# Start-up path of the first normalised row: the sample tile's load, square sum and normalisation done in two column halves

A Trainium2 kernel in raw Bass, reviewed for correctness before it was run.

## The reference

~~~python
import jax, jax.numpy as jnp
from jax import lax
import numpy as np
D_MODEL = 1024
BATCH = 1
SEQ = 512
DEPTH = 2
DEC_BATCH = 8
DEC_SEQ = 16
PAST_LEN = 256
CHUNK = 64
MIX_WIDTH = D_MODEL
RET_WIDTH = MIX_WIDTH // 2
CONV_WIDTH = MIX_WIDTH - RET_WIDTH
N_RET_HEADS = 4
RET_HEAD_DIM = RET_WIDTH // N_RET_HEADS
CONV_K = 3
D_FF = 4 * D_MODEL
ROPE_BASE = 10000.0
RMS_EPS = 1e-6
GN_EPS = 1e-5
IN_COLS = 4 * RET_WIDTH + 3 * CONV_WIDTH
SPLITS = [RET_WIDTH, 2 * RET_WIDTH, 3 * RET_WIDTH, 4 * RET_WIDTH,
          4 * RET_WIDTH + CONV_WIDTH, 4 * RET_WIDTH + 2 * CONV_WIDTH]
kernel_name = "hymba_retention_shortconv_stream_step"
def rms_norm(x, w):
    xf = x.astype(jnp.float32)
    y = xf * lax.rsqrt(jnp.mean(xf * xf, axis=-1, keepdims=True) + RMS_EPS)
    return (y * w.astype(jnp.float32)).astype(x.dtype)
def retention_log_decay():
    return jnp.log(1.0 - jnp.exp2(-5.0 - jnp.arange(N_RET_HEADS, dtype=jnp.float32)))
def rope(x, pos):
    half = RET_HEAD_DIM // 2
    inv = ROPE_BASE ** (-jnp.arange(half, dtype=jnp.float32) / half)
    ang = pos.astype(jnp.float32)[:, None] * inv[None, :]
    cos = jnp.cos(ang)[None, :, None, :]
    sin = jnp.sin(ang)[None, :, None, :]
    x1, x2 = x[..., :half], x[..., half:]
    return jnp.concatenate([x1 * cos - x2 * sin, x1 * sin + x2 * cos], axis=-1)
def retention_chunkwise(q, k, v, r0, chunk):
    b, l, h, d = q.shape
    nc = l // chunk
    def to_chunks(t):
        return t.reshape(b, nc, chunk, h, d).transpose(1, 0, 3, 2, 4)
    lg = retention_log_decay()
    idx = jnp.arange(chunk, dtype=jnp.float32)
    diff = idx[:, None] - idx[None, :]
    causal = diff >= 0
    dmat = jnp.where(causal[None], jnp.exp(jnp.where(causal, diff, 0.0)[None] * lg[:, None, None]), 0.0)
    q_dec = jnp.exp((idx[None, :] + 1.0) * lg[:, None])
    k_dec = jnp.exp((chunk - 1.0 - idx[None, :]) * lg[:, None])
    chunk_dec = jnp.exp(chunk * lg)
    def step(r, qkv):
        qc, kc, vc = qkv
        s = jnp.einsum('bhnd,bhmd->bhnm', qc, kc) * dmat[None]
        o = (jnp.einsum('bhnm,bhmv->bhnv', s, vc)
             + jnp.einsum('bhnd,bhdv->bhnv', qc * q_dec[None, :, :, None], r))
        r = (r * chunk_dec[None, :, None, None]
             + jnp.einsum('bhmd,bhmv->bhdv', kc * k_dec[None, :, :, None], vc))
        return r, o
    r_final, o = lax.scan(step, r0, (to_chunks(q), to_chunks(k), to_chunks(v)))
    o = o.transpose(1, 0, 3, 2, 4).reshape(b, l, h, d)
    return o, r_final
def hybrid_layer(x, pos, r0, conv_buf, chunk, ln1_w, w_in, conv_w, ret_norm_w, w_out,
                 ln2_w, w_up, w_down):
    b, l, _ = x.shape
    n = rms_norm(x, ln1_w)
    proj = n @ w_in
    q, k, v, g, gate_b, gate_c, hc = jnp.split(proj, SPLITS, axis=-1)
    shp = (b, l, N_RET_HEADS, RET_HEAD_DIM)
    qf = rope(q.reshape(shp).astype(jnp.float32), pos)
    kf = rope(k.reshape(shp).astype(jnp.float32), pos) * (RET_HEAD_DIM ** -0.5)
    vf = v.reshape(shp).astype(jnp.float32)
    o, r_new = retention_chunkwise(qf, kf, vf, r0.astype(jnp.float32), chunk)
    mu = jnp.mean(o, axis=-1, keepdims=True)
    oc = o - mu
    o = oc * lax.rsqrt(jnp.mean(oc * oc, axis=-1, keepdims=True) + GN_EPS)
    o = o.reshape(b, l, RET_WIDTH) * ret_norm_w.astype(jnp.float32)
    ret_out = (jax.nn.silu(g.astype(jnp.float32)) * o).astype(x.dtype)
    u = gate_c * hc
    padded = jnp.concatenate([conv_buf.astype(u.dtype), u], axis=1)
    z = padded[:, 0:l] * conv_w[:, 0]
    for j in range(1, CONV_K):
        z = z + padded[:, j:j + l] * conv_w[:, j]
    conv_out = gate_b * z
    new_buf = padded[:, l:]
    x = x + jnp.concatenate([ret_out, conv_out], axis=-1) @ w_out
    h2 = rms_norm(x, ln2_w)
    x = x + jnp.square(jax.nn.relu(h2 @ w_up)) @ w_down
    return x, r_new, new_buf
def setup_inputs(seed: int = 0) -> dict:
    key = jax.random.key(seed)
    ks = jax.random.split(key, 13)
    f32 = jnp.float32
    nrm = jax.random.normal
    return {
        "x_prompt": nrm(ks[0], (BATCH, SEQ, D_MODEL), f32),
        "x_sample": nrm(ks[1], (DEC_BATCH, DEC_SEQ, D_MODEL), f32),
        "state_ret": 0.1 * nrm(ks[2], (DEPTH, DEC_BATCH, N_RET_HEADS, RET_HEAD_DIM, RET_HEAD_DIM), f32),
        "state_conv": nrm(ks[3], (DEPTH, DEC_BATCH, CONV_K - 1, CONV_WIDTH), f32),
        "ln1_w": 1.0 + 0.02 * nrm(ks[4], (DEPTH, D_MODEL), f32),
        "w_in": nrm(ks[5], (DEPTH, D_MODEL, IN_COLS), f32) * D_MODEL ** -0.5,
        "conv_w": nrm(ks[6], (DEPTH, CONV_WIDTH, CONV_K), f32) * CONV_K ** -0.5,
        "ret_norm_w": 1.0 + 0.02 * nrm(ks[7], (DEPTH, RET_WIDTH), f32),
        "w_out": nrm(ks[8], (DEPTH, MIX_WIDTH, D_MODEL), f32) * MIX_WIDTH ** -0.5,
        "ln2_w": 1.0 + 0.02 * nrm(ks[9], (DEPTH, D_MODEL), f32),
        "w_mlp_up": nrm(ks[10], (DEPTH, D_MODEL, D_FF), f32) * D_MODEL ** -0.5,
        "w_mlp_down": nrm(ks[11], (DEPTH, D_FF, D_MODEL), f32) * D_FF ** -0.5,
        "ln_f_w": 1.0 + 0.02 * nrm(ks[12], (D_MODEL,), f32),
    }
def reference(x_prompt, x_sample, state_ret, state_conv, ln1_w, w_in, conv_w, ret_norm_w,
              w_out, ln2_w, w_mlp_up, w_mlp_down, ln_f_w):
    b_p, l_p, _ = x_prompt.shape
    b_s, l_s, _ = x_sample.shape
    pos_p = jnp.arange(l_p)
    pos_s = PAST_LEN + jnp.arange(l_s)
    chunk_p = min(CHUNK, l_p)
    chunk_s = l_s
    xp, xs = x_prompt, x_sample
    ret_p, conv_p, ret_s, conv_s = [], [], [], []
    for i in range(DEPTH):
        r0_p = jnp.zeros((b_p, N_RET_HEADS, RET_HEAD_DIM, RET_HEAD_DIM), jnp.float32)
        buf0_p = jnp.zeros((b_p, CONV_K - 1, CONV_WIDTH), x_prompt.dtype)
        xp, rp, bp = hybrid_layer(xp, pos_p, r0_p, buf0_p, chunk_p, ln1_w[i], w_in[i], conv_w[i],
                                  ret_norm_w[i], w_out[i], ln2_w[i], w_mlp_up[i], w_mlp_down[i])
        xs, rs, bs = hybrid_layer(xs, pos_s, state_ret[i], state_conv[i], chunk_s, ln1_w[i], w_in[i],
                                  conv_w[i], ret_norm_w[i], w_out[i], ln2_w[i], w_mlp_up[i],
                                  w_mlp_down[i])
        ret_p.append(rp)
        conv_p.append(bp)
        ret_s.append(rs)
        conv_s.append(bs)
    y_prompt = rms_norm(xp, ln_f_w)
    y_sample = rms_norm(xs, ln_f_w)
    new_ret_prompt = jnp.stack(ret_p).astype(state_ret.dtype)
    new_conv_prompt = jnp.stack(conv_p).astype(state_conv.dtype)
    new_ret_sample = jnp.stack(ret_s).astype(state_ret.dtype)
    new_conv_sample = jnp.stack(conv_s).astype(state_conv.dtype)
    return (y_prompt, y_sample, new_ret_prompt, new_conv_prompt, new_ret_sample, new_conv_sample)
_drawn_inputs = setup_inputs
def setup_inputs(seed=0):
    import zlib
    import numpy as np
    out = dict(_drawn_inputs(seed))
    spreads = {}
    factors = {'ret_norm_w': 5.777, 'ln_f_w': 8.339, 'ln2_w': 3.457}
    for name, (base, spread) in spreads.items():
        noise = np.random.default_rng([zlib.crc32(name.encode()), seed]).standard_normal(out[name].shape)
        drawn = base * np.exp(spread * noise) if base else spread * noise
        out[name] = __import__('jax').numpy.asarray(drawn.astype(out[name].dtype))
    for name, factor in factors.items():
        out[name] = (out[name] * factor).astype(out[name].dtype)
    return out
~~~

## The kernel before

This version passed the check below.

Parts that the change does not touch are left out, as marked.

~~~python
import numpy as np
import concourse.bass as bass
from concourse import mybir
from contextlib import ExitStack
DEPTH, D, TOK, SEQ, NB, NS = 2, 1024, 640, 512, 8, 16
P = 128
NT = TOK // P
SAMPLE = NT - 1
KT = D // P
H, HD, RW, CW = 4, 128, 512, 512
FT = CW // P
HALF = TOK // 2
NBLK = 4 * D // 1024
HALF_K = KT // 2
UPAD = SEQ + 2 + NB * (NS + 2)
LN_EPS, GN_EPS = 1e-6, 1e-5
ORDER = [SAMPLE, 0, 1, 2, 3]
MLP_PLACE = {0: 0, 1: 1, SAMPLE: 2, 2: 3, 3: 4}
W_IN_ORDER = [1, 2, 0, 3, 5, 6, 4]
GROUPS = ([("K", p) for p in range(NT)] + [("V", p) for p in range(NT)] + [("Q", p) for p in range(NT)]
          + [("G", t) for t in range(NT)]
          + [(s, ft, h) for s in "CHB" for ft in range(FT) for h in range(2)])
GROUP = {g: n for n, g in enumerate(GROUPS)}
MIX = len(GROUPS)
STAGE_START = [GROUP[x] for x in (("K", 0), ("V", 0), ("Q", 0), ("G", 0), ("C", 0, 0), ("H", 0, 0),
                                  ("B", 0, 0))]
MIX_CHUNKS = len(STAGE_START)
PER_LAYER = MIX
CHUNKS = MIX_CHUNKS
WARMING = 7
PIECES = 4
SCALAR_READS = "VC"
MIX_SCALAR = [n for n, g in enumerate(GROUPS) if g[0] in SCALAR_READS]
MIX_VECTOR = [n for n, g in enumerate(GROUPS) if g[0] not in SCALAR_READS]
SCALAR_PER_LAYER = len(MIX_SCALAR)
VECTOR_PER_LAYER = len(MIX_VECTOR)
# ... lines 37 to 40 left out
PARTS = 2 * CHUNKS + 2 * (PIECES - 1)
TURNS = ([("n1", p, c) for p in range(NT) for c in range(2)] + [("k", p) for p in range(NT)]
         + [("q", p) for p in range(NT)] + [("o", t) for t in range(NT)] + [("past",), ("tail",)]
         + [("n2", p, c) for p in range(NT) for c in range(2)])
TURN = {x: n for n, x in enumerate(TURNS)}
SPLIT_TURNS = [n for n, x in enumerate(TURNS) if x[0] == "n1"
# ... lines 47 to 49 left out
GAPS = {("Q", 2): [("S", 0)],
# ... lines 51 to 55 left out
SMALLS = [s for gap in GAPS.values() for s in gap]
SMALL = {s: n for n, s in enumerate(SMALLS)}
TURN_AFTER = {**{("V", p): [("k", p)] for p in range(NT)},
# ... lines 59 to 62 left out
PRODUCTS = 7
B11, B21, SUM_1112, SUM_111222, SUM_1222, B22, SUM_ALL = range(PRODUCTS)
SAMPLE_PARTS = [1, 0, 2]
SAMPLE_PART = {B11: 0, B21: 1, SUM_1222: 0, B22: 2}
QUADS = 2 * NBLK + 1
OUT = -1
ITEMS = QUADS * PRODUCTS
SLOTS = [(0, 1, 3, 2), (3, 1, 2, 0), (2, 1, 0, 3)]
def slot_of(quad, name):
    return SLOTS[quad % 3][("11", "12", "21", "22").index(name)]
RAW_OF = {B11: "11", B21: "21", SUM_1112: "11", SUM_111222: "11", SUM_1222: "12", B22: "22", SUM_ALL: "11"}
SUMS = [(SUM_1112, 0), (SUM_1112, 1), (SUM_111222, 0), (SUM_111222, 1)]
BY_DMA = (1, SUM_1112)
# ... lines 76 to 96 left out
STEPS = mlp_steps()
STEP = {x: n for n, x in enumerate(STEPS)}
# ... lines 99 to 104 left out
X_ADDS = ([(B11, p) for p in range(2)] + [(B21, "sample")]
# ... lines 106 to 113 left out
COPIES = [(i, h) for i in (B11, SUM_1112, SUM_111222) for h in range(2)]
C_SUMS = [(i, h) for i in (B21, SUM_1222, B22) for h in range(2)]
DIFFS = [SUM_1112, SUM_1222, SUM_111222, B22]
def program(nc, x_p, x_s, state_ret, state_conv, norm_rows, ln2_w, w_in, conv_w, ret_w, w_out, w_up, w_down,
            consts, y_p, y_s, new_ret_p, new_conv_p, new_ret_s, new_conv_s):
    f32, f32r = mybir.dt.float32, mybir.dt.float32r
    ALU, ACT = mybir.AluOpType, mybir.ActivationFunctionType
    gamma = [1.0 - 2.0 ** (-5 - h) for h in range(H)]
    ctx = ExitStack()
    with ctx:
        KB = 1024
# ... lines 125 to 139 left out
        UNIT = 8 * KB
# ... lines 141 to 196 left out
        t_diff, s2_raw = [place(f"s_raw{i}", [P, 4, HALF], f32, a_at + offset)
                          for i, offset in ((SUM_1112, 8 * KB), (SUM_111222, 0))]
        mid_at = [vo_at + 5 * KB, spare_at, ret_at]
        sample_mid = [[place(f"sample_mid{i}_{hl}", [P, 4, P], f32r, mid_at[i] + 2 * KB * n) for n, hl in
                       enumerate(("hi", "lo"))] for i in range(3)]
        norm_row = place("norm_row", [P, D], f32)
        NCONST = consts.shape[1]
        const = place("const", [P, NCONST], f32)
        conv_taps = place("conv_taps", [P, FT, 3], f32)
        sums = place("sums", [P, NT], f32)
        var = place("var", [P, NT], f32)
        rstd = place("rstd", [P, NT], f32)
        group_parts = place("group_parts", [P, H, 6], f32)
        group_mv = place("group_mv", [P, H, 2], f32)
        group_var = place("group_var", [P, H], f32)
        group_rstd = place("group_rstd", [P, H], f32)
        minus_half = place("minus_half", [P, H], f32)
        assert at[0] <= nc.sbuf_usable_end, (at[0], nc.sbuf_usable_end)
        c0 = 0
        identity = const[:, 0:P]
        c0 += P
        cos_sin = const[:, c0:c0 + NT * HD].rearrange("p (t c f) -> p t c f", t=NT, c=2)
        c0 += NT * HD
        mask_p = const[:, c0:c0 + RW]
        mask_s = const[:, c0 + RW:c0 + 2 * RW]
# ... lines 222 to 225 left out
        pair = [ctx.enter_context(nc.psum_tensor(f"pair{i}", [P, 2, 512], f32)) for i in range(4)]
# ... lines 227 to 270 left out
        class Signal:
            def __init__(self, name, per_layer, start=0):
                self.sem, self.per_layer, self.start = ctx.enter_context(nc.semaphore(name)), per_layer, start
# ... lines 274 to 276 left out
        identity_in = ctx.enter_context(nc.semaphore("identity_in"))
        consts_in = ctx.enter_context(nc.semaphore("consts_in"))
        x_in = [ctx.enter_context(nc.semaphore(f"x_in{t}")) for t in range(NT)]
        y_out = ctx.enter_context(nc.semaphore("y_out"))
        first_in = [ctx.enter_context(nc.semaphore(f"first_in{k}")) for k in range(PIECES)]
# ... lines 282 to 324 left out
        squares = Signal("squares", 2 * NT)
        rstd_ready = Signal("rstd_ready", 2 * NT)
        xn_ready = Signal("xn_ready", 2 * NT)
        k_rotated = Signal("k_rotated", NT)
        q_rotated = Signal("q_rotated", NT)
        k_decayed = Signal("k_decayed", NT)
        q_spread_ready = Signal("q_spread_ready", H)
        v_spread_ready = Signal("v_spread_ready", H)
        group_stats = Signal("group_stats", NT)
        group_rstd_ready = Signal("group_rstd_ready", NT)
        o_normed = Signal("o_normed", NT)
        o_scaled = Signal("o_scaled", NT)
        sigmoid_ready = Signal("sigmoid_ready", NT)
        o_gated = Signal("o_gated", NT)
        tail_ready = Signal("tail_ready", 1)
        tap0_ready = Signal("tap0_ready", FT)
        stats_step = Signal("stats_step", NT)
        tap_step = Signal("tap_step", 2 * FT)
        eps_step = Signal("eps_step", 3 * NT, start=2)
        spread_zero = Signal("spread_zero", 1)
        half_ready = ctx.enter_context(nc.semaphore("half_ready"))
        STATS = [1, 2, 3, 0, 4]
        STAT = {p: n for n, p in enumerate(STATS)}
        def sample_cols(t2):
            return t2.rearrange("p (b s) -> p b s", b=NB)
        def u_sample(ft, tap):
            return u[:, ft, SEQ + 2:UPAD].rearrange("p (b s) -> p b s", b=NB)[:, :, tap:tap + NS]
        block = ctx.enter_context(nc.Block())
        def load_x(eng, p):
            t = ORDER[p]
            src = x_s.rearrange("b s d -> (b s) d") if t == SAMPLE else x_p[0, t * P:(t + 1) * P, :]
            eng.dma_start(x[:, t], src).then_inc(x_in[t], 16)
        waits_passed = ctx.enter_context(nc.semaphore("waits_passed"))
        def settle(eng):
            eng.sem_inc(waits_passed, 1)
        @block.sync
        def _(sp):
# ... lines 362 to 365 left out
            def load_unit(layer, chunk, half, src, index):
                if chunk is not None:
                    sp.wait_ge(w_lo_ready.sem, w_lo_ready.at(layer, made(chunk - 1, half)))
                    settle(sp)
                sp.dma_start(w_raw[:, half],
                             src[bass.ds(layer, 1), bass.ds(index, 1), half].rearrange("l s p k c -> (l s p) k c")
                             ).then_inc(raw_in[half].sem, 16)
            def load_norm_row(table, index):
                sp.dma_start(norm_row[:], table[bass.ds(index, 1), :].to_broadcast([P, D])).then_inc(
                    norm_row_in.sem, 16)
            def load_state(layer, h):
                sp.dma_start(past_state[h % 2][:],
                             state_ret[bass.ds(layer, 1), :, h].rearrange("l b d v -> (l d) b v")
                             ).then_inc(state_in[h % 2].sem, 16)
            def store_state(layer, h):
                sp.wait_ge(small_read.sem, small_read.at(layer, SMALL["sb", h] + 1))
                sp.dma_start(new_ret_s[bass.ds(layer, 1), :, h].rearrange("l b d v -> (l d) b v"),
                             past_state[h % 2][:]).then_inc(state_out[h % 2].sem, 16)
            load_x(sp, 0)
            sp.dma_start(norm_row[:], norm_rows[0:1, :].to_broadcast([P, D])).then_inc(norm_row_in.sem, 16)
            for k in range(PIECES):
                sp.dma_start(w_raw[:, 0, k], for_w_in[0, W_IN_ORDER[0], 0, :, k]).then_inc(first_in[k], 16)
            sp.sem_inc(raw_in[0].sem, 16)
            load_x(sp, 1)
            load_unit(0, None, 1, for_w_in, W_IN_ORDER[0])
            load_x(sp, 2)
            sp.dma_start(const[:, P:], consts[:, P:]).then_inc(consts_in, 16)
            load_x(sp, 3)
            load_x(sp, 4)
            with sp.Fori(0, DEPTH) as layer:
                def units(chunk, src, index):
                    for half in range(2):
                        load_unit(layer, chunk, half, src, index)
                sp.wait_ge(step_done.sem, step_done.at(layer, 0))
                settle(sp)
                sp.dma_start(ret_row[:], ret_w[bass.ds(layer, 1), :].to_broadcast([P, RW])).then_inc(
                    layer_rows_in.sem, 16)
# ... lines 403 to 408 left out
                units(3, for_w_in, W_IN_ORDER[3])
                sp.wait_ge(xn_ready.sem, xn_ready.at(layer, NT))
                load_norm_row(ln2_w, layer)
                load_unit(layer, 4, 0, for_w_in, W_IN_ORDER[4])
# ... lines 413 to 436 left out
                for quad in range(1, QUADS):
# ... lines 438 to 442 left out
                    if quad == 1:
                        sp.wait_ge(xn_ready.sem, xn_ready.at(layer, 2 * NT))
                        load_norm_row(norm_rows, layer + 1)
                sp.wait_ge(step_done.sem, step_done.at(layer, STEP["up", NBLK - 1, SUM_ALL, 1] + 1))
# ... lines 447 to 458 left out
            for p in range(NT):
                t = ORDER[p]
                sp.wait_ge(xn_ready.sem, xn_ready.at(DEPTH, p + 1))
                dst = y_s.rearrange("b s d -> (b s) d") if t == SAMPLE else y_p[0, t * P:(t + 1) * P, :]
                if p < NT - 1:
                    sp.dma_start(dst, xn[:, p] if p < 2 else x[:, t]).then_inc(y_out, 16)
                else:
                    sp.dma_start(dst[:, 0:D // 2], x[:, t, 0:D // 2]).then_inc(y_out, 16)
                    sp.wait_ge(xn_ready.sem, xn_ready.at(DEPTH, NT + 1))
                    sp.dma_start(dst[:, D // 2:], x[:, t, D // 2:]).then_inc(y_out, 16)
            sp.wait_ge(y_out, 16 * (NT + 1))
        @block.tensor
        def _(pe):
            three = ((0, 0), (0, 1), (1, 0))
            norms = (norm_hi, norm_lo)
            pe.sem_inc(group_done.sem, 1)
            pe.sem_inc(step_done.sem, 1)
            pe.wait_ge(x_in[SAMPLE], 16)
            for _ in range(WARMING):
                pe.matmul(small_bank[2][:, 0:P], x[:, SAMPLE, 0:P], x[:, SAMPLE, 0:P], start=True, stop=True)
            pe.wait_ge(identity_in, 16)
            def wait_unit(layer, chunk, half, piece=PIECES - 1):
                pe.wait_ge(w_hi_ready.sem, w_hi_ready.at(layer, made(chunk, half, piece)))
                pe.wait_ge(w_lo_ready.sem, w_lo_ready.at(layer, made(chunk, half, piece)))
            def tokens_product(out, tile, act, k_of, w_of, before=None):
                ks = k_of
                for n, k in enumerate(ks):
                    if before:
                        before(n)
                    for m, (a, b) in enumerate(three):
                        mm = pe.matmul(out, act[a][:, k, tile * P:(tile + 1) * P], w_of(b, n),
                                       start=(n == 0 and m == 0), stop=(n == len(ks) - 1 and m == 2))
                return mm
            def features_product(out, ft, half, chunk, before=None):
                for k in range(KT):
                    if before:
                        before(k)
                    for m, (a, b) in enumerate(three):
                        mm = pe.matmul(out, w_of(chunk, k // 4, a)[:, k % 4, ft * P:(ft + 1) * P],
                                       norms[b][:, k, half * HALF:(half + 1) * HALF],
                                       start=(k == 0 and m == 0), stop=(k == KT - 1 and m == 2))
                return mm
            def turn(layer, what):
                n = TURN[what]
                kind = what[0]
                last = n - 2 if kind != "n2" else n - 4 if what[1] in (2, 4) else -1
                if last >= 0:
                    pe.wait_ge(turn_read.sem, turn_read.at(layer, last + 1))
                    if last in SPLIT_TURNS:
                        pe.wait_ge(turn_lo.sem, turn_lo.at(layer, split_turns_to(last)))
                out = turned_in(what)
                if kind in ("n1", "n2"):
                    p, c = what[1:]
                    if c == 0:
                        pe.wait_ge(xn_ready.sem, xn_ready.at(layer, NT * (kind == "n2") + p + 1))
                    src = [xn[:, p % 2, (4 * c + i) * P:(4 * c + i + 1) * P] for i in range(4)]
                elif kind == "k":
                    pe.wait_ge(k_rotated.sem, k_rotated.at(layer, what[1] + 1))
                    src = [k_rot[:, ORDER[what[1]], i * P:(i + 1) * P] for i in range(4)]
                elif kind == "q":
                    pe.wait_ge(q_rotated.sem, q_rotated.at(layer, what[1] + 1))
                    src = [q_rot[:, what[1] % 2, i * P:(i + 1) * P] for i in range(4)]
                elif kind == "o":
                    pe.wait_ge(o_gated.sem, o_gated.at(layer, what[1] + 1))
                    src = [o[:, what[1], i * P:(i + 1) * P] for i in range(4)]
                if kind == "past":
                    pe.wait_ge(past_in.sem, past_in.at(layer, 16))
                    settle(pe)
                    for i in range(FT):
                        mm = pe.transpose(out[:, i * 2 * NB:(i + 1) * 2 * NB], conv_rows[0:2 * NB, i * P:(i + 1) * P],
# ... lines 529 to 537 left out
            def small(layer, what):
# ... lines 539 to 565 left out
                elif kind == "so":
                    h = p
                    pe.wait_ge(q_spread_ready.sem, q_spread_ready.at(layer, h + 1))
                    pe.wait_ge(state_in[h % 2].sem, state_in[h % 2].at(layer, 16 * (h // 2 + 1)))
                    pe.matmul(out[:, 0:HD], scores_s[:, h], v[:, SAMPLE, h * HD:(h + 1) * HD], start=True, stop=False)
                    for b in range(NB):
                        mm = pe.matmul(out[:, 0:HD], q_spread[:, b], past_state[h % 2][:, b],
                                       start=False, stop=(b == NB - 1))
                else:
                    h, c = p, int(kind == "sb")
                    pe.wait_ge(v_spread_ready.sem, v_spread_ready.at(layer, h + 1))
                    if (h, c) == (0, 0):
                        pe.wait_ge(k_decayed.sem, k_decayed.at(layer, 1))
                    mm = pe.matmul(out[:], k_rot[:, SAMPLE, h * HD:(h + 1) * HD], v_spread[:, 4 * c:4 * c + 4],
                                   start=True, stop=True)
                mm.then_inc(small_done.sem, 1)
            for c in range(2):
                turn(0, ("n1", 0, c))
            with pe.Fori(0, DEPTH) as layer:
                for n, g in enumerate(GROUPS):
                    stage, chunk = g[0], max(c for c in range(MIX_CHUNKS) if STAGE_START[c] <= n)
                    out = mix_bank[n % 3]
                    if n >= 3:
                        if n - 3 in MIX_SCALAR:
                            pe.wait_ge(scalar_read.sem, scalar_read.at(layer, MIX_SCALAR.index(n - 3) + 1))
                        else:
                            pe.wait_ge(vector_read.sem, vector_read.at(layer, MIX_VECTOR.index(n - 3) + 1))
                    def rows_there(c):
                        last = TURN["n1", g[1], c]
                        pe.wait_ge(turn_read.sem, turn_read.at(layer, last + 1))
                        pe.wait_ge(turn_lo.sem, turn_lo.at(layer, split_turns_to(last)))
                    if stage == "K":
                        rows_there(0)
                    def weights_there(k, first=(n == STAGE_START[chunk]), chunk=chunk, stage=stage):
                        if stage == "K" and k == KT // 2 and g[1] + 1 < NT:
                            for c in range(2):
                                turn(layer, ("n1", g[1] + 1, c))
# ... lines 603 to 745 left out
        def _(act):
# ... lines 747 to 755 left out
            def split_chunk(layer, chunk, groups_before):
                for half in range(2):
                    split_unit(layer, chunk, half, groups_before)
            def square(layer, base, p, tile):
                if p >= 2 and base == 0:
                    act.wait_ge(turned.sem, turned.at(layer, TURN["n1", p - 2, 1] + 1))
                elif p >= 2:
                    act.wait_ge(squares.sem, squares.at(layer, NT + p - 1))
                nc.scalar.activation((squares_2 if base else xn)[:, p % 2], x[:, tile], ACT.Square,
                                     accum_out=sums[:, p:p + 1]).then_inc(squares.sem, 1)
            def read_n2(layer, tile, c, src):
                for half, cols, of in n2_parts(tile):
# ... lines 768 to 803 left out
                    dst, src = conv_rows[0:2 + 2 * NB, :], src[0:2 + 2 * NB, :]
                nc.scalar.activation(dst, src, ACT.Copy).then_inc(turn_read.sem, 1)
            act.dma_start(identity, consts[:, 0:P]).then_inc(identity_in, 16)
            def square1(layer, p):
                act.wait_ge(x_in[ORDER[p]], 16)
                act.wait_ge(x_added.sem, x_added.at(layer, 0))
                square(layer, 0, p, ORDER[p])
            def split_piece(k):
                act.wait_ge(first_in[k], 16)
                nc.scalar.activation(w_of(0, 0, 0)[:, k], w_raw[:, 0, k], ACT.Copy).then_inc(w_hi_ready.sem, 1)
            act.wait_ge(half_ready, 1)
            nc.scalar.activation(group_rstd[:], minus_half[:], ACT.Sigmoid)
            act.wait_ge(x_in[ORDER[0]], 16)
            square(0, 0, 0, ORDER[0])
            for k in range(PIECES - 1):
                split_piece(k)
            read_turn(0, ("n1", 0, 0))
            split_piece(PIECES - 1)
            read_turn(0, ("n1", 0, 1))
            act.wait_ge(x_in[ORDER[1]], 16)
            square(0, 0, 1, ORDER[1])
            split_first(0, 1)
            with act.Fori(0, DEPTH) as layer:
                for c in range(2):
                    read_turn(layer, ("n1", 1, c))
                for p in range(2, NT):
                    square1(layer, p)
# ... lines 831 to 933 left out
                def square_hidden(b, hh, of, scale):
                    act.wait_ge(hidden_summed.sem, hidden_summed.at(layer, b * len(C_SUMS) + C_SUMS.index((of, 1)) + 1))
                    nc.scalar.activation(hh, hh, ACT.Relu, scale=scale).then_inc(quarter_relu.sem, 1)
                    act.wait_ge(quarter_relu.sem, quarter_relu.at(layer, 3 * b + {B21: 1, SUM_1222: 2, B22: 3}[of]))
                    nc.scalar.activation(hh, hh, ACT.Square).then_inc(hidden_ready.sem, 1)
                def last_half(b, h):
                    act.wait_ge(step_done.sem, step_done.at(layer, STEP["up", b, SUM_ALL, h] + 1))
                    hh = halves(up21, h)
                    nc.scalar.activation(hh, up_chain[h][:, :, 0:HALF], ACT.Relu).then_inc(last_relu.sem, 1)
                    act.wait_ge(last_relu.sem, last_relu.at(layer, 2 * b + h + 1))
                    nc.scalar.activation(hh, hh, ACT.Square).then_inc(hidden_ready.sem, 1)
                def mid_hi_of(b, n):
                    if n == 2:
# ... lines 947 to 1104 left out
            for p in range(2, NT):
                done = {2: (B22, 1), 3: (SUM_ALL, 0), 4: (SUM_ALL, 1)}[p]
                act.wait_ge(x_added.sem, x_added.at(DEPTH - 1, x_adds_to(NBLK - 1, *done)))
                nc.scalar.activation(squares_out[:, p % 2], x[:, ORDER[p]], ACT.Square,
                                     accum_out=sums[:, p:p + 1]).then_inc(squares.sem, 1)
        @block.gpsimd
        def _(pool):
            nc.gpsimd.memset(minus_half[:], -0.5).then_inc(half_ready, 1)
            pool.wait_ge(half_ready, 1)
            eps_n, turn_of = [0], [0]
            def rstd_of(out, tmp, src, scale, eps, done):
                settle(pool)
                nc.gpsimd.tensor_scalar(tmp, src, scale, eps, ALU.mult, ALU.add).then_inc(eps_step.sem, 1)
                eps_n[0] += 1
                pool.wait_ge(eps_step.sem, eps_step.at(turn_of[0], eps_n[0]))
                nc.gpsimd.tensor_tensor(out, tmp, minus_half[:, 0:tmp.shape[1]], ALU.pow).then_inc(done.sem, 1)
            def row_rstd(layer, base, p):
                pool.wait_ge(squares.sem, squares.at(layer, base + p + 1))
                rstd_of(rstd[:, p:p + 1], var[:, p:p + 1], sums[:, p:p + 1], 1.0 / D, LN_EPS, rstd_ready)
            def rotate(layer, stage, p, dst, done):
                pool.wait_ge(vector_read.sem, vector_read.at(layer, MIX_VECTOR.index(GROUP[stage, p]) + 1))
                a = dst.rearrange("p (h c f) -> p h c f", h=H, c=2)
                b = rope_tmp[:].rearrange("p (h c f) -> p h c f", h=H, c=2)
                nc.gpsimd.tensor_tensor(a[:, :, 0], a[:, :, 0], b[:, :, 1], ALU.subtract)
                nc.gpsimd.tensor_tensor(a[:, :, 1], a[:, :, 1], b[:, :, 0], ALU.add).then_inc(done.sem, 1)
            def decay_k(layer, p):
                if p == 0:
                    pool.wait_ge(consts_in, 16)
                pool.wait_ge(turned.sem, turned.at(layer, TURN["k", p] + 1))
                kk = k_rot[:, ORDER[p]].rearrange("p (h f) -> p h f", h=H)
                nc.gpsimd.tensor_tensor(kk, kk, k_decay[:, int(p == 0)].unsqueeze(2).to_broadcast([P, H, HD]),
                                        ALU.mult).then_inc(k_decayed.sem, 1)
            def spread_q(layer, h):
                pool.wait_ge(turn_read.sem, turn_read.at(layer, TURN["q", 0] + 1))
                if h == 0:
                    pool.wait_ge(spread_zero.sem, spread_zero.at(layer, 1))
                else:
                    pool.wait_ge(small_done.sem, small_done.at(layer, SMALL["so", h - 1] + 1))
                settle(pool)
                ins = nc.gpsimd.tensor_copy(diagonal_blocks(q_spread), sample_cols(qT_s[:, h]))
                ins.then_inc(q_spread_ready.sem, 1)
            def spread_v(layer, h):
                if h >= 1:
                    pool.wait_ge(small_done.sem, small_done.at(layer, SMALL["sb", h - 1] + 1))
                vv = v[:, SAMPLE, h * HD:(h + 1) * HD]
                nc.gpsimd.tensor_tensor(v_spread[:], vv.unsqueeze(1).to_broadcast([P, NB, HD]),
# ... lines 1151 to 1156 left out
            def finish_o(layer, p):
                pool.wait_ge(o_normed.sem, o_normed.at(layer, STAT[p] + 1))
                if STAT[p] == 0:
                    pool.wait_ge(layer_rows_in.sem, layer_rows_in.at(layer, 32))
                oo = o[:, ORDER[p]]
                nc.gpsimd.tensor_tensor(oo, oo, ret_row[:], ALU.mult).then_inc(o_scaled.sem, 1)
            def group_norm(layer, p):
                pool.wait_ge(group_stats.sem, group_stats.at(layer, STAT[p] + 1))
                rstd_of(group_rstd[:], group_var[:], group_mv[:, :, 1], 1.0, GN_EPS, group_rstd_ready)
            def serve_streams(layer, h):
                spread_q(layer, h)
                spread_v(layer, h)
            eps_n[0] = -2
            row_rstd(0, 0, 0)
            row_rstd(0, 0, 1)
            with pool.Fori(0, DEPTH) as layer:
                eps_n[0], turn_of[0] = 0, layer
                pool.wait_ge(step_done.sem, step_done.at(layer, 0))
                settle(pool)
                nc.gpsimd.memset(q_spread[:], 0.0).then_inc(spread_zero.sem, 1)
                for p in range(NT):
                    if p + 2 < NT:
                        row_rstd(layer, 0, p + 2)
                    rotate(layer, "K", p, k_rot[:, ORDER[p]], k_rotated)
                for p in range(NT):
                    decay_k(layer, p)
                pool.wait_ge(scalar_read.sem, scalar_read.at(layer, 1))
                spread_v(layer, 0)
                for p in range(NT):
# ... lines 1186 to 1197 left out
                def add_onto(quad, onto, name, done):
                    settle(pool)
                    pool.dma_start(raws[:, slot_of(quad, onto)], quad_weights(layer, quad, name),
                                   accum_op=ALU.add).then_inc(done.sem, 16)
                def add_half(h):
                    quad, i = BY_DMA
                    pool.wait_ge(half_lo.sem, half_lo.at(layer, 2 * (quad * PRODUCTS + B11) + h + 1))
                    settle(pool)
                    pool.dma_start(raw_half(quad, "11", h), quad_weights(layer, quad, "12")[:, :, h * 256:(h + 1) * 256],
                                   accum_op=ALU.add).then_inc(first_summed[h].sem, 16)
                for quad in range(QUADS):
                    if quad == BY_DMA[0]:
                        slot = slot_of(quad, "12")
                        pool.wait_ge(slot_in[slot].sem, slot_in[slot].at(layer, 16 * (quad + 1)))
                    else:
                        pool.wait_ge(weights_summed.sem, weights_summed.at(layer, sums_to(quad, SUM_1112, 1)))
                    add_onto(quad, "12", "22", onto_12)
                    pool.wait_ge(half_lo.sem, half_lo.at(layer, 2 * (quad * PRODUCTS + SUM_111222) + 2))
                    add_onto(quad, "11", "21", onto_11)
                    if quad == 0:
# ... lines 1218 to 1230 left out
        def _(dve):
# ... lines 1232 to 1247 left out
            def split_chunk(layer, chunk):
                for half in range(2):
                    split_unit(layer, chunk, half)
            def normalise(layer, base, p, tile, row_count):
                dve.wait_ge(rstd_ready.sem, rstd_ready.at(layer, base + p + 1))
                dve.wait_ge(norm_row_in.sem, norm_row_in.at(layer, row_count))
                nc.vector.scalar_tensor_tensor(out=xn[:, p % 2], in0=x[:, tile], scalar=rstd[:, p:p + 1],
                                               in1=norm_row[:], op0=ALU.mult, op1=ALU.mult).then_inc(xn_ready.sem, 1)
            def normalise_last(p, pieces=1):
                dve.wait_ge(rstd_ready.sem, rstd_ready.at(DEPTH, p + 1))
                dve.wait_ge(norm_row_in.sem, norm_row_in.at(DEPTH, 16))
                for i in range(pieces):
                    cols = slice(i * D // pieces, (i + 1) * D // pieces)
                    xx = x[:, ORDER[p], cols]
                    nc.vector.scalar_tensor_tensor(out=xx, in0=xx, scalar=rstd[:, p:p + 1], in1=norm_row[:, cols],
                                                   op0=ALU.mult, op1=ALU.mult).then_inc(xn_ready.sem, 1)
            def read_n2_lo(tile, c, src):
                for half, cols, of in n2_parts(tile):
# ... lines 1266 to 1358 left out
            def gate_o(layer, t):
                n = GROUP["G", t]
                dve.wait_ge(sigmoid_ready.sem, sigmoid_ready.at(layer, t + 1))
                gg = gate[:, (t + 1) % 2]
                nc.vector.tensor_tensor(gg, gg, mix_bank[n % 3][:], ALU.mult).then_inc(vector_read.sem, 1)
            def finish_gate(layer, t):
                dve.wait_ge(vector_read.sem, vector_read.at(layer, MIX_VECTOR.index(GROUP["G", t]) + 1))
                dve.wait_ge(o_scaled.sem, o_scaled.at(layer, STAT[ORDER.index(t)] + 1))
                nc.vector.tensor_tensor(o[:, t], o[:, t], gate[:, (t + 1) % 2], ALU.mult).then_inc(o_gated.sem, 1)
            def add_to_x(layer, b, i, which):
                if which == "sample":
                    dve.wait_ge(step_done.sem, step_done.at(layer, STEP["down sample", b, i] + 1))
                    t, dh, src, op = SAMPLE, int(i == B22), sample_bank, ALU.add
                else:
                    dve.wait_ge(step_done.sem, step_done.at(layer, STEP["down", b, i, 1, which] + 1))
                    t, dh, op = {B11: (0, 0, ALU.add), B21: (0, 0, ALU.add), SUM_1112: (2, 1, ALU.subtract),
                                 SUM_111222: (0, 1, ALU.subtract), SUM_1222: (2, 1, ALU.subtract),
                                 B22: (0, 1, ALU.subtract), SUM_ALL: (2, 0, ALU.add)}[i]
                    t += which
                    src = {B21: bank_b, SUM_1112: bank_c, B22: bank_c}.get(i, bank_a)[which]
                xx = x[:, t, dh * 512:(dh + 1) * 512]
                nc.vector.tensor_tensor(xx, xx, src[:], op).then_inc(x_added.sem, 1)
            normalise(0, 0, 0, ORDER[0], 16)
            split_first(0, 0, range(2))
            read_turn_lo(0, ("n1", 0, 0))
            split_first(0, 0, range(2, PIECES))
            read_turn_lo(0, ("n1", 0, 1))
            normalise(0, 0, 1, ORDER[1], 16)
            split_first(0, 1)
            for c in range(2):
                read_turn_lo(0, ("n1", 1, c))
            with dve.Fori(0, DEPTH) as layer:
                for p in range(NT):
                    if 1 < p + 1 < NT:
                        for c in range(2):
                            read_turn_lo(layer, ("n1", p + 1, c))
                    if p + 2 < NT:
                        normalise(layer, 0, p + 2, ORDER[p + 2], 16)
                    rope(layer, "K", p, k_rot[:, ORDER[p]], k_rotated)
                    if p in (2, 3):
# ... lines 1399 to 1464 left out
                def weight_sum(quad, i, h):
# ... lines 1466 to 1469 left out
                    out = raw_half(quad, "11", h)
                    nc.vector.tensor_tensor(out, out, raw_half(quad, name, h), ALU.add).then_inc(weights_summed.sem, 1)
                def halves(t, h):
                    return t[:, 2 * h:2 * h + 2]
                def hidden_sum(b, i, h):
# ... lines 1475 to 1481 left out
                    src = (up_chain if i == SUM_1222 else up_other)[h][:, :, 0:HALF]
                    nc.vector.tensor_tensor(hh, hh, src, ALU.add).then_inc(hidden_summed.sem, 1)
                def hidden_mix(b, h):
                    dve.wait_ge(product_copied.sem, product_copied.at(
                        layer, b * len(COPIES) + COPIES.index((SUM_111222, h)) + 1))
                    hh = halves(up12, h)
                    nc.vector.tensor_tensor(hh, hh, halves(up22, h), ALU.add).then_inc(hidden_mixed.sem, 1)
                def sample_lo(b, n):
                    dve.wait_ge(mid_hi.sem, mid_hi.at(layer, mid_to(b, n)))
# ... lines 1491 to 1526 left out
                def last_difference():
                    dve.wait_ge(s3_ready.sem, s3_ready.at(layer, 1))
                    nc.vector.scalar_tensor_tensor(out=s4_raw[:], in0=t12[:], scalar=-1.0, in1=s2_raw[:],
                                                   op0=ALU.mult, op1=ALU.subtract).then_inc(s4_ready.sem, 1)
                def in_diff_lo_of(n):
                    dve.wait_ge(in_diff_hi.sem, in_diff_hi.at(layer, n + 1))
# ... lines 1533 to 1665 left out
                for ft in range(FT):
                    dve.wait_ge(tap0_ready.sem, tap0_ready.at(layer, ft + 1))
                    zp, zs = z[:, ft % 2, 0:SEQ], sample_cols(z[:, ft % 2, SEQ:TOK])
                    for tap in (1, 2):
# ... lines 1670 to 1672 left out
                        nc.vector.scalar_tensor_tensor(out=zs, in0=u_sample(ft, tap), scalar=w, in1=zs,
                                                       op0=ALU.mult, op1=ALU.add).then_inc(tap_step.sem, 1)
                        dve.wait_ge(tap_step.sem, tap_step.at(layer, 2 * ft + tap))
                    for half in range(2):
# ... lines 1677 to 1679 left out
                        nc.vector.tensor_tensor(hidden[:, 1, ft, cols], z[:, ft % 2, cols], mix_bank[n % 3][:, 0:HALF],
                                                ALU.mult).then_inc(vector_read.sem, 1)
                        if (ft, half) == (FT - 1, 0):
                            a_item_lo(OUT, B21)
# ... lines 1684 to 1714 left out
def shape_constants():
    pos = np.concatenate([np.arange(SEQ), np.tile(256 + np.arange(NS), NB)]).astype(np.float32)
# ... lines 1717 to 1733 left out
def kernel(**inputs):
# ... lines 1735 to 1742 left out
    args = [nc.dram_tensor("in_" + n, a[n].shape, mybir.dt.float32, kind="ExternalInput").ap() for n in names]
    outs = [("y_p", (1, SEQ, D)), ("y_s", (NB, NS, D)), ("ret_p", (DEPTH, 1, H, HD, HD)), ("conv_p", (DEPTH, 1, 2, CW)),
            ("ret_s", (DEPTH, NB, H, HD, HD)), ("conv_s", (DEPTH, NB, 2, CW))]
    args += [nc.dram_tensor("out_" + n, s, mybir.dt.float32, kind="ExternalOutput").ap() for n, s in outs]
# ... lines 1747 to 1750 left out
~~~

## The change

The first row tile (the sample tokens) gates everything at kernel start, so its load is split into two 512-column DMAs with separate semaphores. PE warming and the ScalarE square of the left half can then begin while the right half is still arriving. GpSimd prepares the left half's contribution plus epsilon early and adds the right half's sum when it lands. VectorE normalises in halves, so the first four transposes start before the whole row is done.

~~~diff
--- before.py
+++ after.py
@@ -205,8 +205,10 @@
         conv_taps = place("conv_taps", [P, FT, 3], f32)
         sums = place("sums", [P, NT], f32)
         var = place("var", [P, NT], f32)
         rstd = place("rstd", [P, NT], f32)
+        left_sum = place("left_sum", [P, 1], f32)
+        left_var = place("left_var", [P, 1], f32)
         group_parts = place("group_parts", [P, H, 6], f32)
         group_mv = place("group_mv", [P, H, 2], f32)
         group_var = place("group_var", [P, H], f32)
         group_rstd = place("group_rstd", [P, H], f32)
@@ -339,11 +341,15 @@
         tail_ready = Signal("tail_ready", 1)
         tap0_ready = Signal("tap0_ready", FT)
         stats_step = Signal("stats_step", NT)
         tap_step = Signal("tap_step", 2 * FT)
-        eps_step = Signal("eps_step", 3 * NT, start=2)
+        eps_step = Signal("eps_step", 3 * NT, start=1)
         spread_zero = Signal("spread_zero", 1)
         half_ready = ctx.enter_context(nc.semaphore("half_ready"))
+        left_in = ctx.enter_context(nc.semaphore("left_in"))
+        left_squares = ctx.enter_context(nc.semaphore("left_squares"))
+        left_ready = ctx.enter_context(nc.semaphore("left_ready"))
+        left_xn = ctx.enter_context(nc.semaphore("left_xn"))
         STATS = [1, 2, 3, 0, 4]
         STAT = {p: n for n, p in enumerate(STATS)}
         def sample_cols(t2):
             return t2.rearrange("p (b s) -> p b s", b=NB)
@@ -380,9 +386,11 @@
             def store_state(layer, h):
                 sp.wait_ge(small_read.sem, small_read.at(layer, SMALL["sb", h] + 1))
                 sp.dma_start(new_ret_s[bass.ds(layer, 1), :, h].rearrange("l b d v -> (l d) b v"),
                              past_state[h % 2][:]).then_inc(state_out[h % 2].sem, 16)
-            load_x(sp, 0)
+            for half in range(2):
+                sp.dma_start(x[:, SAMPLE, half * 512:(half + 1) * 512],
+                             x_s.rearrange("b s d -> (b s) d")[:, half * 512:(half + 1) * 512]).then_inc((left_in, x_in[SAMPLE])[half], 16)
             sp.dma_start(norm_row[:], norm_rows[0:1, :].to_broadcast([P, D])).then_inc(norm_row_in.sem, 16)
             for k in range(PIECES):
                 sp.dma_start(w_raw[:, 0, k], for_w_in[0, W_IN_ORDER[0], 0, :, k]).then_inc(first_in[k], 16)
             sp.sem_inc(raw_in[0].sem, 16)
@@ -472,9 +480,9 @@
             three = ((0, 0), (0, 1), (1, 0))
             norms = (norm_hi, norm_lo)
             pe.sem_inc(group_done.sem, 1)
             pe.sem_inc(step_done.sem, 1)
-            pe.wait_ge(x_in[SAMPLE], 16)
+            pe.wait_ge(left_in, 16)
             for _ in range(WARMING):
                 pe.matmul(small_bank[2][:, 0:P], x[:, SAMPLE, 0:P], x[:, SAMPLE, 0:P], start=True, stop=True)
             pe.wait_ge(identity_in, 16)
             def wait_unit(layer, chunk, half, piece=PIECES - 1):
@@ -497,9 +505,9 @@
                         mm = pe.matmul(out, w_of(chunk, k // 4, a)[:, k % 4, ft * P:(ft + 1) * P],
                                        norms[b][:, k, half * HALF:(half + 1) * HALF],
                                        start=(k == 0 and m == 0), stop=(k == KT - 1 and m == 2))
                 return mm
-            def turn(layer, what):
+            def turn(layer, what, by_halves=False):
                 n = TURN[what]
                 kind = what[0]
                 last = n - 2 if kind != "n2" else n - 4 if what[1] in (2, 4) else -1
                 if last >= 0:
@@ -508,9 +516,11 @@
                         pe.wait_ge(turn_lo.sem, turn_lo.at(layer, split_turns_to(last)))
                 out = turned_in(what)
                 if kind in ("n1", "n2"):
                     p, c = what[1:]
-                    if c == 0:
+                    if by_halves and c == 0:
+                        pe.wait_ge(left_xn, 1)
+                    elif by_halves or c == 0:
                         pe.wait_ge(xn_ready.sem, xn_ready.at(layer, NT * (kind == "n2") + p + 1))
                     src = [xn[:, p % 2, (4 * c + i) * P:(4 * c + i + 1) * P] for i in range(4)]
                 elif kind == "k":
                     pe.wait_ge(k_rotated.sem, k_rotated.at(layer, what[1] + 1))
@@ -579,9 +589,9 @@
                     mm = pe.matmul(out[:], k_rot[:, SAMPLE, h * HD:(h + 1) * HD], v_spread[:, 4 * c:4 * c + 4],
                                    start=True, stop=True)
                 mm.then_inc(small_done.sem, 1)
             for c in range(2):
-                turn(0, ("n1", 0, c))
+                turn(0, ("n1", 0, c), by_halves=True)
             with pe.Fori(0, DEPTH) as layer:
                 for n, g in enumerate(GROUPS):
                     stage, chunk = g[0], max(c for c in range(MIX_CHUNKS) if STAGE_START[c] <= n)
                     out = mix_bank[n % 3]
@@ -812,10 +822,14 @@
                 act.wait_ge(first_in[k], 16)
                 nc.scalar.activation(w_of(0, 0, 0)[:, k], w_raw[:, 0, k], ACT.Copy).then_inc(w_hi_ready.sem, 1)
             act.wait_ge(half_ready, 1)
             nc.scalar.activation(group_rstd[:], minus_half[:], ACT.Sigmoid)
-            act.wait_ge(x_in[ORDER[0]], 16)
-            square(0, 0, 0, ORDER[0])
+            act.wait_ge(left_in, 16)
+            nc.scalar.activation(xn[:, 0, 0:512], x[:, SAMPLE, 0:512], ACT.Square, accum_out=left_sum[:]
+                                 ).then_inc(left_squares, 1)
+            act.wait_ge(x_in[SAMPLE], 16)
+            nc.scalar.activation(xn[:, 0, 512:], x[:, SAMPLE, 512:], ACT.Square, accum_out=sums[:, 0:1]
+                                 ).then_inc(squares.sem, 1)
             for k in range(PIECES - 1):
                 split_piece(k)
             read_turn(0, ("n1", 0, 0))
             split_piece(PIECES - 1)
@@ -1165,10 +1179,18 @@
                 rstd_of(group_rstd[:], group_var[:], group_mv[:, :, 1], 1.0, GN_EPS, group_rstd_ready)
             def serve_streams(layer, h):
                 spread_q(layer, h)
                 spread_v(layer, h)
-            eps_n[0] = -2
-            row_rstd(0, 0, 0)
+            pool.wait_ge(left_squares, 1)
+            settle(pool)
+            nc.gpsimd.tensor_scalar(left_var[:], left_sum[:], 1.0 / D, LN_EPS, ALU.mult, ALU.add).then_inc(left_ready, 1)
+            pool.wait_ge(squares.sem, 1)
+            pool.wait_ge(left_ready, 1)
+            nc.gpsimd.tensor_scalar(var[:, 0:1], sums[:, 0:1], 1.0 / D, left_var[:], ALU.mult, ALU.add
+                                    ).then_inc(left_ready, 1)
+            pool.wait_ge(left_ready, 2)
+            nc.gpsimd.tensor_tensor(rstd[:, 0:1], var[:, 0:1], minus_half[:, 0:1], ALU.pow).then_inc(rstd_ready.sem, 1)
+            eps_n[0] = -1
             row_rstd(0, 0, 1)
             with pool.Fori(0, DEPTH) as layer:
                 eps_n[0], turn_of[0] = 0, layer
                 pool.wait_ge(step_done.sem, step_done.at(layer, 0))
@@ -1377,9 +1399,15 @@
                     t += which
                     src = {B21: bank_b, SUM_1112: bank_c, B22: bank_c}.get(i, bank_a)[which]
                 xx = x[:, t, dh * 512:(dh + 1) * 512]
                 nc.vector.tensor_tensor(xx, xx, src[:], op).then_inc(x_added.sem, 1)
-            normalise(0, 0, 0, ORDER[0], 16)
+            dve.wait_ge(rstd_ready.sem, 1)
+            dve.wait_ge(norm_row_in.sem, 16)
+            for half in range(2):
+                cols = slice(half * 512, (half + 1) * 512)
+                nc.vector.scalar_tensor_tensor(out=xn[:, 0, cols], in0=x[:, SAMPLE, cols], scalar=rstd[:, 0:1],
+                                               in1=norm_row[:, cols], op0=ALU.mult, op1=ALU.mult
+                                               ).then_inc((left_xn, xn_ready.sem)[half], 1)
             split_first(0, 0, range(2))
             read_turn_lo(0, ("n1", 0, 0))
             split_first(0, 0, range(2, PIECES))
             read_turn_lo(0, ("n1", 0, 1))
~~~

## The check

The check is the build for the chip, then a run in the instruction-level simulator with its race detector on. The run must end, and the outputs must be finite and agree with the reference within bounds. The ways it can end:

A. it passes
B. a data race: two accesses to the same memory (SBUF, PSUM or DRAM) that nothing orders, a PSUM bank conflict among them
C. a semaphore race: a wait that different increments can meet, or an increment or clear that is not ordered with a wait and can change what the wait sees
D. deadlock or hang: instructions wait on each other for ever, whether the build finds the cycle, the simulator stops, or the run times out
E. NaN or inf turns up in an output or on the way
F. wrong values: finite, but they differ from the reference by more than the check allows
G. a read of memory that was never written or still holds another tile's data, or an access out of bounds
H. the build refuses the kernel: no space, an operand or instruction that the hardware rules do not allow, or a check of the builder such as low-precision accumulation
I. the chip stops the program with an error

## The review, before the run

**Load of `x[:, SAMPLE]`.** Two DMAs write disjoint columns. The left increments `left_in` and the right increments `x_in[SAMPLE]`, 16 each. One semaphore per transfer avoids the mixed-count trap that the Trainium skill's DMA page describes.
- PE warming now waits `pe.wait_ge(left_in, 16)` and reads only `x[:, SAMPLE, 0:P]`, inside the left half.
- `x_in[SAMPLE]` no longer means the whole tile. In the visible code its only waiter is ScalarE, which has already waited for `left_in`; `square1` is called only for p ≥ 2, tiles 1, 2 and 3.

**Scratch `xn[:, 0]`.** ScalarE writes both halves as discarded squares, then VectorE overwrites them. GpSimd waits `left_squares` ≥ 1 and `squares.sem` ≥ 1 before it produces `rstd_ready`. VectorE waits `rstd_ready.sem` ≥ 1, so both squares are complete, and both halves of `x` have landed.

**GpSimd chain.**
- `left_var` is written with `left_ready` = 1 and read as a pointer scalar after `pool.wait_ge(left_ready, 1)`.
- `var[:, 0:1]` raises `left_ready` to 2, and the power instruction waits for 2.
- Only these two instructions increment `left_ready`, and the second sits behind the wait for the first, so no wait can be met by the wrong increment.
- `minus_half` is covered by the earlier `pool.wait_ge(half_ready, 1)`.

**Counts.**
- `squares`, `rstd_ready` and `xn_ready` each still get one increment for row 0, so their later targets stand.
- `eps_step` loses one pre-loop increment. `start` goes from 2 to 1 and `eps_n` from -2 to -1.
- `row_rstd(0, 0, 1)` raises `eps_step` to 1 and `eps_n` to 0. Its target is 1 + 0 + 0 = 1, taking `at` as start plus layers plus count.
- Before the change the same formula gave 1 and 2 for the two rows, which is consistent. Every loop target falls by one along with the real count.
- Raw waits of 1, 1 and 16 equal the old `at(0, …)` values. The first norm-row DMA alone had to meet `at(0, 16)`, so that start is 0.

**PE halves.** For `by_halves`, c = 0 waits `left_xn` ≥ 1 and reads columns 0–511. c = 1 takes the `elif` and waits `xn_ready.at(0, 1)`, then reads 512–1023. Calls inside the loop keep the default and the old behaviour. Neither initial turn has `last >= 0`, as before, and the PSUM destinations are unchanged.

**Reuse.**
- The next writer of `xn[:, 0]` is ScalarE's square for p = 2, which waits `turned` for `("n1", 0, 1)`. PE has then finished both halves.
- `norm_row` is reloaded after `xn_ready` reaches NT. The left normalisation signals only `left_xn`, but PE waits on that. The chain PE → `turned` → square 2 → `rstd_ready` → normalise 2 → `xn_ready` orders it before the reload.
- `left_sum` and `left_var` are used once.

**Numerics.** left/D + eps + right/D equals the old mean plus epsilon; only summation order differs. Both accumulators are written before they are read. The two normalisations cover all 1024 columns.

**Operands.** `tensor_scalar` on GpSimd now mixes an immediate with an fp32 [P, 1] pointer. The skill's VectorE pages describe such scalar operands, but no visible GpSimd line uses this form.

**Space.** Two [P, 1] fp32 tiles add a few bytes per partition before `assert at[0] <= nc.sbuf_usable_end`. The margin is not visible. Four more semaphores are taken from the 256 on the core, of which some are reserved.

**Progress.** The left DMA is SP's first, and the right follows without a wait. No engine waits for something its own output must release, so the chain ScalarE → GpSimd → VectorE → PE is acyclic.

**Least trust.** The second GpSimd `tensor_scalar`: it has the pointer operand, and it follows two waits with no `settle(pool)`, whereas `rstd_of` settles before its own. Its ordering still holds, since both waits precede it in the same stream, and GpSimd `tensor_tensor` instructions follow waits without settling.

Chances: A 0.83, B 0.04, C 0.03, D 0.02, E 0.01, F 0.01, G 0.01, H 0.04, I 0.01.
Forecast: A.

## The result

The version passed the check. It also gave the right result on a Trainium2 chip.

## An earlier try

An earlier version of this change failed with a semaphore race:

~~~text
SemaphoreRace: Activation (I-6010) waits for semaphore $106 x_in4 >= 16, which can be met by SP (I-126) (incremented it to 16) and also by SP (I-127) (incremented it to 32): on hardware the wait may pass after either.
~~~

From that version to this one:

~~~diff
--- before.py
+++ after.py
@@ -339,18 +339,19 @@
         sigmoid_ready = Signal("sigmoid_ready", NT)
         o_gated = Signal("o_gated", NT)
         tail_ready = Signal("tail_ready", 1)
         tap0_ready = Signal("tap0_ready", FT)
         stats_step = Signal("stats_step", NT)
         tap_step = Signal("tap_step", 2 * FT)
         eps_step = Signal("eps_step", 3 * NT, start=1)
         spread_zero = Signal("spread_zero", 1)
         half_ready = ctx.enter_context(nc.semaphore("half_ready"))
+        left_in = ctx.enter_context(nc.semaphore("left_in"))
         left_squares = ctx.enter_context(nc.semaphore("left_squares"))
         left_ready = ctx.enter_context(nc.semaphore("left_ready"))
         left_xn = ctx.enter_context(nc.semaphore("left_xn"))
         STATS = [1, 2, 3, 0, 4]
         STAT = {p: n for n, p in enumerate(STATS)}
         def sample_cols(t2):
             return t2.rearrange("p (b s) -> p b s", b=NB)
         def u_sample(ft, tap):
             return u[:, ft, SEQ + 2:UPAD].rearrange("p (b s) -> p b s", b=NB)[:, :, tap:tap + NS]
@@ -382,19 +383,19 @@
                 sp.dma_start(past_state[h % 2][:],
                              state_ret[bass.ds(layer, 1), :, h].rearrange("l b d v -> (l d) b v")
                              ).then_inc(state_in[h % 2].sem, 16)
             def store_state(layer, h):
                 sp.wait_ge(small_read.sem, small_read.at(layer, SMALL["sb", h] + 1))
                 sp.dma_start(new_ret_s[bass.ds(layer, 1), :, h].rearrange("l b d v -> (l d) b v"),
                              past_state[h % 2][:]).then_inc(state_out[h % 2].sem, 16)
             for half in range(2):
                 sp.dma_start(x[:, SAMPLE, half * 512:(half + 1) * 512],
-                             x_s.rearrange("b s d -> (b s) d")[:, half * 512:(half + 1) * 512]).then_inc(x_in[SAMPLE], 16)
+                             x_s.rearrange("b s d -> (b s) d")[:, half * 512:(half + 1) * 512]).then_inc((left_in, x_in[SAMPLE])[half], 16)
             sp.dma_start(norm_row[:], norm_rows[0:1, :].to_broadcast([P, D])).then_inc(norm_row_in.sem, 16)
             for k in range(PIECES):
                 sp.dma_start(w_raw[:, 0, k], for_w_in[0, W_IN_ORDER[0], 0, :, k]).then_inc(first_in[k], 16)
             sp.sem_inc(raw_in[0].sem, 16)
             load_x(sp, 1)
             load_unit(0, None, 1, for_w_in, W_IN_ORDER[0])
             load_x(sp, 2)
             sp.dma_start(const[:, P:], consts[:, P:]).then_inc(consts_in, 16)
             load_x(sp, 3)
@@ -474,19 +475,19 @@
                     sp.wait_ge(xn_ready.sem, xn_ready.at(DEPTH, NT + 1))
                     sp.dma_start(dst[:, D // 2:], x[:, t, D // 2:]).then_inc(y_out, 16)
             sp.wait_ge(y_out, 16 * (NT + 1))
         @block.tensor
         def _(pe):
             three = ((0, 0), (0, 1), (1, 0))
             norms = (norm_hi, norm_lo)
             pe.sem_inc(group_done.sem, 1)
             pe.sem_inc(step_done.sem, 1)
-            pe.wait_ge(x_in[SAMPLE], 16)
+            pe.wait_ge(left_in, 16)
             for _ in range(WARMING):
                 pe.matmul(small_bank[2][:, 0:P], x[:, SAMPLE, 0:P], x[:, SAMPLE, 0:P], start=True, stop=True)
             pe.wait_ge(identity_in, 16)
             def wait_unit(layer, chunk, half, piece=PIECES - 1):
                 pe.wait_ge(w_hi_ready.sem, w_hi_ready.at(layer, made(chunk, half, piece)))
                 pe.wait_ge(w_lo_ready.sem, w_lo_ready.at(layer, made(chunk, half, piece)))
             def tokens_product(out, tile, act, k_of, w_of, before=None):
                 ks = k_of
                 for n, k in enumerate(ks):
@@ -816,22 +817,22 @@
             def square1(layer, p):
                 act.wait_ge(x_in[ORDER[p]], 16)
                 act.wait_ge(x_added.sem, x_added.at(layer, 0))
                 square(layer, 0, p, ORDER[p])
             def split_piece(k):
                 act.wait_ge(first_in[k], 16)
                 nc.scalar.activation(w_of(0, 0, 0)[:, k], w_raw[:, 0, k], ACT.Copy).then_inc(w_hi_ready.sem, 1)
             act.wait_ge(half_ready, 1)
             nc.scalar.activation(group_rstd[:], minus_half[:], ACT.Sigmoid)
-            act.wait_ge(x_in[SAMPLE], 16)
+            act.wait_ge(left_in, 16)
             nc.scalar.activation(xn[:, 0, 0:512], x[:, SAMPLE, 0:512], ACT.Square, accum_out=left_sum[:]
                                  ).then_inc(left_squares, 1)
-            act.wait_ge(x_in[SAMPLE], 32)
+            act.wait_ge(x_in[SAMPLE], 16)
             nc.scalar.activation(xn[:, 0, 512:], x[:, SAMPLE, 512:], ACT.Square, accum_out=sums[:, 0:1]
                                  ).then_inc(squares.sem, 1)
             for k in range(PIECES - 1):
                 split_piece(k)
             read_turn(0, ("n1", 0, 0))
             split_piece(PIECES - 1)
             read_turn(0, ("n1", 0, 1))
             act.wait_ge(x_in[ORDER[1]], 16)
             square(0, 0, 1, ORDER[1])
~~~

## Which parts matter

Each of these was run through the same check:

- the change without its part at lines 583 to 817 (from `turn(0, ("n1", 0, c))`) of the kernel before: deadlocked ("DeadlockException: Deadlock detected! / simulate(): machine quiescent with 30 timeline(s) still parked — deadlock: /   core 0 I-176: parked on SemWait { wait: SyncWait { sync_type: semaphore, id: 156, ant_name: Some("w_lo_ready"), wait_mode: sem_ge_reg, wait_value: None, wait_reg: Some("SP_tmp_173") }, receive_overhead_ns: 0 }")
- the change without its part at lines 1169 to 1381 (from `eps_n[0] = -2`) of the kernel before: was refused by the build ("AssertionError:  /   line 1184, in _: row_rstd(0, 0, 0) /   line 1137, in row_rstd: rstd_of(rstd[:, p:p + 1], var[:, p:p + 1], sums[:, p:p + 1], 1.0 / D, LN_EPS, rstd_ready)")

## Why

**Left and right halves of `x[:, SAMPLE]`.** Each DMA has its own semaphore: `.then_inc((left_in, x_in[SAMPLE])[half], 16)`. PE and ScalarE wait `left_in` ≥ 16 before they touch the left half. ScalarE waits `x_in[SAMPLE]` ≥ 16 before the right half.

The earlier try shows that the separate semaphore is needed. Both DMAs there raised `x_in[SAMPLE]`, to 16 and then 32, and the left-half wait was still for 16. The tool reported that "Activation (I-6010) waits for semaphore $106 x_in4 >= 16, which can be met by SP (I-126) ... and also by SP (I-127)". PE's warming wait had the same form in that version, though the tool names only Activation. The wait for 32 needed both transfers in full and is not in the report.

**GpSimd's chain.** In code order GpSimd waits `left_squares` ≥ 1, writes `left_var`, waits `squares.sem` and `left_ready`, writes `var[:, 0:1]`, waits `left_ready` ≥ 2, and raises the result to the power. Only ScalarE's left-half square raises `left_squares`. Each wait on `left_ready` is met by the one increment before it, because the second producer comes after the first wait.

The run without lines 583 to 817 removed both the split squares and `by_halves`. The old whole-row square raises `squares` but never `left_squares`.
- GpSimd stops at `pool.wait_ge(left_squares, 1)`, ahead of every write of `rstd`.
- VectorE's wait `dve.wait_ge(rstd_ready.sem, 1)` stands before `split_first(0, 0, range(2))`, so the first unit's low parts are never made.
- SP is then parked on `w_lo_ready`, as the message prints. The other parked timelines are not printed, so the first two links are read from the code, in which the body of `split_first` is not printed.

The run removes both places together. By the code the missing square alone explains the stop, since the old PE wait on `xn_ready` would still be met once VectorE had normalised the right half. Neither half was run alone.

**`eps_step`.** One pre-loop increment is gone, so `start` is 1 and `eps_n` begins at -1. `row_rstd(0, 0, 1)` brings `eps_n` to 0, and its target is 1 + 0 = 1, which is the one real increment so far.

The run without lines 1169 to 1381 kept `start=1` but restored `eps_n[0] = -2`. The first `row_rstd(0, 0, 0)` then asks for 1 − 1 = 0, and the build stopped in that call with an AssertionError. The assertion's text and the body of `at` are not printed, so the zero target is the likely cause and not a stated one. Leaving `start=2` with the new code would put every target one above the real count and stop GpSimd (not run).

**`xn[:, 0]`.** Both discarded squares must finish before VectorE overwrites the row. VectorE waits `rstd_ready`, which follows both `left_squares` and `squares`. PE's first turn of four transposes waits `left_xn` and its second `xn_ready`, matching the columns each reads. Waiting only for `left_xn` in both turns would leave the right half unordered (not run).

**Numbers.** left/D + eps + right/D is the old mean plus epsilon in another order. The outputs stayed within the check's bounds.

**Not settled.** The runs do not show whether the second GpSimd `tensor_scalar` would need `settle(pool)` under other surroundings. No timing is shown, so whether the split start is faster is also open.

## On a chip

This version also gave the right result on a Trainium2 chip, so the GpSimd pointer operand and the semaphore order worked there. A right run does not exclude an order that occurs rarely. For the shared semaphore of the earlier try, the Trainium skill's page on DMA bandwidth and descriptors says that early completions of a second transfer can fill the first one's count, so that fault could pass some chip runs unnoticed.

## The review in hindsight

The forecast was right. The first bullet block decided it: it observed that "One semaphore per transfer avoids the mixed-count trap", which is the fault that stopped the earlier try. The `eps_step` count was the other decisive step. It worked out a target of 1 for the remaining pre-loop row and noted that start and count both move by one, and the run with the old GpSimd code fits this. The review took `at` as start plus layers plus count and said so.

It named the second GpSimd `tensor_scalar` as the place of least trust, for its pointer operand and the missing `settle(pool)`. The build accepted it, and the simulator and the chip gave right results. The doubt was fairly marked and given little weight. No real flaw shows in the review.

## What to carry to other kernels

When one transfer is split in two so that work can start on the first part, give each part its own semaphore, and check that every reader of both parts is ordered after both. Two unordered transfers that increment one semaphore let a wait for the first count be met by the second, and the race detector reported it here. When a counted increment moves out of a shared path, change the start value and the running count together and recompute the first target by hand. Every wait on a new semaphore needs its producer in the same change, as the deadlock without the split squares shows.
